# Reordering the tail of the spatial-gating loop on the Scalar and Vector engines, and the start of the PEER query/key-score pipeline on the Tensor and Scalar engines

A Trainium2 kernel in raw Bass, reviewed for correctness before it was run.

## The reference

~~~python
import math
import jax, jax.numpy as jnp
from jax import lax
import numpy as np
D_MODEL = 1024
BATCH = 1
SEQ = 256
DEPTH = 2
N_MIXERS = 2
HEAD_DIM = 64
N_Q_HEADS = D_MODEL // HEAD_DIM
N_KV_HEADS = N_Q_HEADS // 4
GQA_GROUP = N_Q_HEADS // N_KV_HEADS
WINDOW = 128
BLOCK = 128
REL_BUCKETS = 32
REL_MAX_DIST = 128
QKV_DIM = (N_Q_HEADS + 2 * N_KV_HEADS) * HEAD_DIM
CHUNK = 128
D_FFN_SG = 6 * D_MODEL
D_GATE = D_FFN_SG // 2
N_SG_GROUPS = 8
SG_GROUP_DIM = D_GATE // N_SG_GROUPS
N_KEYS = 128
N_EXPERTS = N_KEYS * N_KEYS
PEER_HEADS = 8
PEER_TOPK = 16
D_KEY = 256
D_HALF = D_KEY // 2
TOKEN_CHUNK = 128
NORM_EPS = 1e-6
LN_EPS = 1e-5
N_ATTN_LAYERS = (DEPTH + N_MIXERS - 1) // N_MIXERS
N_SG_LAYERS = DEPTH // N_MIXERS
kernel_name = "hybrid_swa_gmlp_peer_encoder"
def rms_norm(x, g):
    xf = x.astype(jnp.float32)
    y = xf * lax.rsqrt(jnp.mean(xf * xf, axis=-1, keepdims=True) + NORM_EPS)
    return (y * g.astype(jnp.float32)).astype(x.dtype)
def t5_bucket(rel):
    nb = REL_BUCKETS // 2
    max_exact = nb // 2
    ret = jnp.where(rel > 0, nb, 0)
    n = jnp.abs(rel)
    nf = jnp.maximum(n, 1).astype(jnp.float32)
    large = max_exact + (jnp.log(nf / max_exact) / math.log(REL_MAX_DIST / max_exact)
                         * (nb - max_exact)).astype(jnp.int32)
    large = jnp.minimum(large, nb - 1)
    return ret + jnp.where(n < max_exact, n, large)
def windowed_gqa_attention(h, w_in, w_out, sink, rel_table):
    B, S, _ = h.shape
    nb = S // BLOCK
    qkv = h @ w_in
    q, k, v = jnp.split(qkv, [N_Q_HEADS * HEAD_DIM, (N_Q_HEADS + N_KV_HEADS) * HEAD_DIM], axis=-1)
    q = q.reshape(B, nb, BLOCK, N_KV_HEADS, GQA_GROUP, HEAD_DIM) * (HEAD_DIM ** -0.5)
    k = k.reshape(B, S, N_KV_HEADS, HEAD_DIM)
    v = v.reshape(B, S, N_KV_HEADS, HEAD_DIM)
    pad = ((0, 0), (BLOCK, BLOCK), (0, 0), (0, 0))
    kp = jnp.pad(k, pad).reshape(B, nb + 2, BLOCK, N_KV_HEADS, HEAD_DIM)
    vp = jnp.pad(v, pad).reshape(B, nb + 2, BLOCK, N_KV_HEADS, HEAD_DIM)
    def band(t):
        return jnp.concatenate([t[:, :-2], t[:, 1:-1], t[:, 2:]], axis=2)
    kb, vb = band(kp), band(vp)
    qi = jnp.arange(BLOCK)[:, None]
    kj = jnp.arange(3 * BLOCK)[None, :]
    rel = kj - BLOCK - qi
    bias = rel_table[t5_bucket(rel)]
    bias = bias.astype(jnp.float32).transpose(2, 0, 1).reshape(N_KV_HEADS, GQA_GROUP, BLOCK, 3 * BLOCK)
    key_pos = (jnp.arange(nb)[:, None] - 1) * BLOCK + jnp.arange(3 * BLOCK)[None, :]
    valid = (jnp.abs(rel) <= WINDOW)[None] & ((key_pos >= 0) & (key_pos < S))[:, None, :]
    sink_f = sink.astype(jnp.float32).reshape(N_KV_HEADS, GQA_GROUP, 1, 1)
    def attend(args):
        qb, kb_, vb_, m = args
        s = jnp.einsum('bqhgd,bkhd->bhgqk', qb, kb_).astype(jnp.float32) + bias
        s = jnp.where(m, s, -jnp.inf)
        mx = jnp.maximum(jnp.max(s, axis=-1, keepdims=True), sink_f)
        p = jnp.exp(s - mx)
        denom = jnp.sum(p, axis=-1, keepdims=True) + jnp.exp(sink_f - mx)
        p = (p / denom).astype(vb_.dtype)
        return jnp.einsum('bhgqk,bkhd->bqhgd', p, vb_)
    out = lax.map(attend, (q.transpose(1, 0, 2, 3, 4, 5), kb.transpose(1, 0, 2, 3, 4),
                           vb.transpose(1, 0, 2, 3, 4), valid))
    out = out.transpose(1, 0, 2, 3, 4, 5).reshape(B, S, N_Q_HEADS * HEAD_DIM)
    return out @ w_out
def chunked_spatial_gating(h, w_in, ln_g, ln_b, w_sp, b_sp, w_out):
    B, S, _ = h.shape
    nc = S // CHUNK
    z = jax.nn.gelu(h @ w_in)
    u, v = jnp.split(z, 2, axis=-1)
    vf = v.astype(jnp.float32)
    mu = jnp.mean(vf, axis=-1, keepdims=True)
    var = jnp.mean(jnp.square(vf - mu), axis=-1, keepdims=True)
    v = ((vf - mu) * lax.rsqrt(var + LN_EPS) * ln_g.astype(jnp.float32)
         + ln_b.astype(jnp.float32)).astype(h.dtype)
    v = v.reshape(B, nc, CHUNK, N_SG_GROUPS, SG_GROUP_DIM)
    mixed = jnp.einsum('gpq,bcqgd->bcpgd', w_sp, v) + b_sp.T[None, None, :, :, None]
    gated = u * mixed.reshape(B, S, D_GATE)
    return gated @ w_out
def peer(h, w_query, sub_keys, expert_down, expert_up):
    B, S, D = h.shape
    T = B * S
    x = h.reshape(T, D)
    q = (x @ w_query).reshape(T, PEER_HEADS, 2, D_HALF)
    s = jnp.einsum('thcd,hckd->thck', q, sub_keys).astype(jnp.float32)
    s1, i1 = lax.top_k(s[:, :, 0], PEER_TOPK)
    s2, i2 = lax.top_k(s[:, :, 1], PEER_TOPK)
    cand = (s1[..., :, None] + s2[..., None, :]).reshape(T, PEER_HEADS, PEER_TOPK * PEER_TOPK)
    cidx = (i1[..., :, None] * N_KEYS + i2[..., None, :]).reshape(T, PEER_HEADS, PEER_TOPK * PEER_TOPK)
    top_s, pos = lax.top_k(cand, PEER_TOPK)
    idx = jnp.take_along_axis(cidx, pos, axis=-1)
    gate = jax.nn.softmax(top_s, axis=-1).astype(h.dtype)
    nch = T // TOKEN_CHUNK
    def experts(args):
        xc, ic, gc = args
        a = jax.nn.gelu(jnp.einsum('cd,chkd->chk', xc, expert_down[ic]))
        return jnp.einsum('chk,chkd->cd', a * gc, expert_up[ic])
    y = lax.map(experts, (x.reshape(nch, TOKEN_CHUNK, D),
                          idx.reshape(nch, TOKEN_CHUNK, PEER_HEADS, PEER_TOPK),
                          gate.reshape(nch, TOKEN_CHUNK, PEER_HEADS, PEER_TOPK)))
    return y.reshape(B, S, D)
def setup_inputs(seed: int = 0) -> dict:
    key = jax.random.key(seed)
    ks = jax.random.split(key, 20)
    nrm = jax.random.normal
    f32 = jnp.float32
    return {
        "x": nrm(ks[0], (BATCH, SEQ, D_MODEL), f32),
        "rel_table": 0.5 * nrm(ks[1], (REL_BUCKETS, N_Q_HEADS), f32),
        "mix_norm_g": 1.0 + 0.05 * nrm(ks[2], (DEPTH, D_MODEL), f32),
        "attn_w_in": nrm(ks[3], (N_ATTN_LAYERS, D_MODEL, QKV_DIM), f32) * D_MODEL ** -0.5,
        "attn_w_out": nrm(ks[4], (N_ATTN_LAYERS, N_Q_HEADS * HEAD_DIM, D_MODEL), f32) * (N_Q_HEADS * HEAD_DIM) ** -0.5,
        "attn_sink": 0.5 * nrm(ks[5], (N_ATTN_LAYERS, N_Q_HEADS), f32),
        "sg_w_in": nrm(ks[6], (N_SG_LAYERS, D_MODEL, D_FFN_SG), f32) * D_MODEL ** -0.5,
        "sg_ln_g": 1.0 + 0.05 * nrm(ks[7], (N_SG_LAYERS, D_GATE), f32),
        "sg_ln_b": 0.02 * nrm(ks[8], (N_SG_LAYERS, D_GATE), f32),
        "sg_w_spatial": nrm(ks[9], (N_SG_LAYERS, N_SG_GROUPS, CHUNK, CHUNK), f32) * CHUNK ** -0.5,
        "sg_b_spatial": 1.0 + 0.02 * nrm(ks[10], (N_SG_LAYERS, N_SG_GROUPS, CHUNK), f32),
        "sg_w_out": nrm(ks[11], (N_SG_LAYERS, D_GATE, D_MODEL), f32) * D_GATE ** -0.5,
        "ffn_norm_g": 1.0 + 0.05 * nrm(ks[12], (DEPTH, D_MODEL), f32),
        "peer_w_query": nrm(ks[13], (DEPTH, D_MODEL, PEER_HEADS * D_KEY), f32) * D_MODEL ** -0.5,
        "peer_sub_keys": nrm(ks[14], (DEPTH, PEER_HEADS, 2, N_KEYS, D_HALF), f32) * D_HALF ** -0.5,
        "peer_down": nrm(ks[15], (DEPTH, N_EXPERTS, D_MODEL), f32) * D_MODEL ** -0.5,
        "peer_up": nrm(ks[16], (DEPTH, N_EXPERTS, D_MODEL), f32) * PEER_HEADS ** -0.5,
        "final_norm_g": 1.0 + 0.05 * nrm(ks[17], (D_MODEL,), f32),
    }
def reference(x, rel_table, mix_norm_g, attn_w_in, attn_w_out, attn_sink, sg_w_in, sg_ln_g,
              sg_ln_b, sg_w_spatial, sg_b_spatial, sg_w_out, ffn_norm_g, peer_w_query,
              peer_sub_keys, peer_down, peer_up, final_norm_g):
    h = x
    for i in range(DEPTH):
        j = i // N_MIXERS
        hn = rms_norm(h, mix_norm_g[i])
        if i % N_MIXERS == 0:
            h = h + windowed_gqa_attention(hn, attn_w_in[j], attn_w_out[j], attn_sink[j], rel_table)
        else:
            h = h + chunked_spatial_gating(hn, sg_w_in[j], sg_ln_g[j], sg_ln_b[j],
                                           sg_w_spatial[j], sg_b_spatial[j], sg_w_out[j])
        h = h + peer(rms_norm(h, ffn_norm_g[i]), peer_w_query[i], peer_sub_keys[i],
                     peer_down[i], peer_up[i])
    return rms_norm(h, final_norm_g)
_drawn_inputs = setup_inputs
def setup_inputs(seed=0):
    import zlib
    import numpy as np
    out = dict(_drawn_inputs(seed))
    spreads = {}
    factors = {}
    for name, (base, spread) in spreads.items():
        noise = np.random.default_rng([zlib.crc32(name.encode()), seed]).standard_normal(out[name].shape)
        drawn = base * np.exp(spread * noise) if base else spread * noise
        out[name] = __import__('jax').numpy.asarray(drawn.astype(out[name].dtype))
    for name, factor in factors.items():
        out[name] = (out[name] * factor).astype(out[name].dtype)
    return out
~~~

## The kernel before

This version passed the check below.

Parts that the change does not touch are left out, as marked.

~~~python
from contextlib import ExitStack
import numpy as np
import concourse.bass as bass
from concourse import mybir
F32 = mybir.dt.float32
F32R = mybir.dt.float32r
BF16 = mybir.dt.bfloat16
U16 = mybir.dt.uint16
U32 = mybir.dt.uint32
ALU = mybir.AluOpType
ACT = mybir.ActivationFunctionType
AX = mybir.AxisListType
P = 128
D = 1024
T = 256
TT = T // P
KD = D // P
DEPTH = 2
HEADS, DH = 16, 64
PAIRS = HEADS // 2
KEYS = 3 * P
BUCKETS, MAX_DIST = 32, 128
FF = 3072
FT = FF // P
PH, TOPK, NK = 8, 16, 128
ITEMS = TT * PH
P1_BANKS = 4
WIDE, NARROW = 4, 4
CAND = WIDE * TOPK + (TOPK - WIDE) * NARROW
HALF = NK // 2
SLOT = 7
SLOTS_FROM = 2
FIRST_ITEMS = 3
ZERO_UNITS = 4
TURN_ORDER = (0, 2, 1, 3, 4, 6, 5, 7)
FILL = 16
START_FILL = 30
PACE_FROM = tuple(range(11, 139, 8))
G_TILES = 4
RMS_EPS, LN_EPS = 1e-6, 1e-5
MASKED = -1.0e30
LOWEST = -3.0e38
GROUP = 4
RAW = 4
SPLIT = 4
AHEAD = 2
ATTN_UNITS, SG_V_UNITS, SG_UNITS, QUERY_UNITS = 20, 24, 72, 16
MIX_UNITS = (ATTN_UNITS, SG_UNITS)
SG_LOADS = 16
MIX_P1 = (10, FT)
FIRST_HEADS = 4
MIX_OPERANDS = PAIRS + 2
# ... lines 53 to 56 left out
ROWS_OF_THREE = ((0, 6), (6, 11), (11, 16))
# ... lines 58 to 61 left out
PAIRED = ((0, 7, 4), (7, 14, 2), (14, 21, 0), (21, 32, 4))
# ... lines 63 to 72 left out
class Count:
    def __init__(self, sem):
        self.sem, self.base, self.n, self.i, self.per_pass = sem, 0, 0, 0, 0
    def loop(self, i, per_pass, start=0):
        assert self.per_pass == 0
        self.base, self.n, self.i, self.per_pass = self.base + self.n - start * per_pass, 0, i, per_pass
    def end(self, stop):
        assert self.n == self.per_pass, (self.n, self.per_pass)
        self.base, self.n, self.i, self.per_pass = self.base + stop * self.n, 0, 0, 0
# ... lines 82 to 86 left out
def build(nc, x, attn_units, sg_units, query_units, down_units, up_units, sub_keys, rel_table, bucket_map, sink,
          mix_g, final_g, ln_g, ln_b, w_spatial, b_spatial, out):
    h_kept = nc.dram_tensor("h_kept", (P, TT * D), F32, kind="Internal").ap()
    gates = [nc.dram_tensor(f"gates{n}", (NK, P, T), F32, kind="Internal").ap() for n in range(DEPTH)]
    bias_rows = nc.dram_tensor("bias_rows", (HEADS, 4 * P), F32, kind="Internal").ap()
    with ExitStack() as ctx:
        def sb(name, shape, dt=F32):
            return ctx.enter_context(nc.sbuf_tensor(name, shape, dt))
        def sem(name):
            return ctx.enter_context(nc.semaphore(name))
# ... lines 97 to 119 left out
        HI = HALF * T
        H_COLUMN = HALF + 48
        KEYS_COLUMN = HALF + 22
        SCORES_COLUMN = NK - 22
# ... lines 124 to 177 left out
        psum = ctx.enter_context(nc.psum_tensor("psum", [P, 8, 512], F32))
# ... lines 179 to 266 left out
        def _(sp):
# ... lines 268 to 286 left out
            for layer in range(DEPTH):
# ... lines 288 to 290 left out
                for c in range(GROUP):
# ... lines 292 to 294 left out
                    load(u["query"] + c, queries(0, c))
                stream(u["query"], QUERY_UNITS, queries, 1)
                stream(u["down"], NK, rows(down_units[layer]))
                def up_weights(c, i):
# ... lines 299 to 309 left out
                for c in range(GROUP):
                    sp.dma_start(g_t[c][:, P:T], gates[layer][c, :, P:T]).then_inc(g_second[c], 16)
                with sp.Fori(1, NK // GROUP) as i:
                    for c in range(GROUP):
                        up_weights(c, i)
# ... lines 315 to 321 left out
        def _(pool):
# ... lines 323 to 355 left out
            def scatter(layer):
                pool.wait_ge(zeroed, 16 * (layer + 1) * (NK // ZERO_UNITS))
                flat = bass.AP(gates[layer].tensor, 0, [[1, NK * P * T], [1, 1]])
                for m in range(ITEMS):
# ... lines 360 to 364 left out
                    for k in range(TOPK):
                        if k % 2 == 0:
                            pool.wait_ge(used, unit0[layer]["query"] + PACE_FROM[m] + k // 2)
                        pool.indirect_dma_start(flat, bass.IndirectOffsetOnAxis(address[:, TOPK * m + k:TOPK * m + k + 1], 0),
                                                whole[:, t, head, k:k + 1], None, element_offset=P * t
# ... lines 370 to 421 left out
        def _(act):
            def split_hi(n, i=0, group=GROUP):
                turns = group // RAW
                act.wait_ge(landed[n % RAW], i * (16 * turns) + 16 * (n // RAW + 1))
                if not (isinstance(i, int) and n < SPLIT):
                    act.wait_ge(used, i * group + (n - SPLIT + 1))
                act.copy(w_hi[n % SPLIT][:, :], raw[n % RAW][:, :]).then_inc(hi_done, 1)
# ... lines 429 to 455 left out
            for layer in range(DEPTH):
                u, p = unit0[layer], p10[layer]
                norm_parts(2 * layer)
                if layer == 0:
# ... lines 460 to 469 left out
                    def take_queries(j, unit, i=0):
                        act.wait_ge(used, i * GROUP + (unit + 1))
                        if j or not isinstance(i, int):
                            act.wait_ge(sc_done, i * 2 + j)
                        act.copy(q_back, p1[0].rearrange("p (b q) -> p b q", b=2)).then_inc(p1_read, 1)
# ... lines 475 to 480 left out
                    def take_turned(j, b, i=0):
                        act.wait_ge(pt_done, i * 4 + (2 * j + b + 1))
                        if not (j == 0 and isinstance(i, int)):
                            act.wait_ge(pv_done, i * 2 + j)
                        act.copy(prob_t[b][:, :, ::-1], psum[:, 5, :].rearrange("p (n q) -> p n q", n=4)
# ... lines 486 to 492 left out
                    def pair(j, i=0):
# ... lines 494 to 500 left out
                        take_turned(j, 1, i)
                        if not uw:
                            exponentials_of(j + 1, 1, i)
                        if uw:
# ... lines 505 to 518 left out
                    pair(1)
                    with act.Fori(0, 2) as i:
                        pair(2, i)
                        pair(3, i)
# ... lines 523 to 535 left out
                else:
                    def v_column(c):
                        act.wait_ge(used, u["mix"] + 4 * c + 4)
                        for t in range(TT):
                            act.activation(v_sg[:, t, 512 * c:512 * c + 512], psum[:, 2 * (c % 2) + t, :], ACT.Gelu_apprx_tanh
                                           ).then_inc(zv_read, 1)
                    for c in range(SG_V_UNITS // 4):
                        for n in range(4):
                            split_hi(u["mix"] + 4 * c + n + AHEAD)
                            if c and n == 0:
                                v_column(c - 1)
                    m = u["mix"] + SG_V_UNITS
                    split_hi(m + 2)
                    v_column(SG_V_UNITS // 4 - 1)
                    split_hi(m + 3)
                    def take_u(j, unit, i=0):
                        act.wait_ge(used, i * GROUP + (u["mix"] + unit + 1))
                        if not (j < 2 and isinstance(i, int)):
                            act.wait_ge(gated_done, i * 2 + (j - 1))
                        act.activation(u_t[j % 2], p1[j % 2], ACT.Gelu_apprx_tanh).then_inc(p1_read, 1)
                    def take_gated(j, i=0):
                        act.wait_ge(gated_done, i * 2 + (j + 1))
                        if not (j < 2 and isinstance(i, int)):
                            act.wait_ge(used, i * GROUP + (u["mix"] + sg_o(j - 2) + 1))
                        act.copy(l_hi[j % 2][:, :], gated[j % 2]).then_inc(l_hi_done, 1)
                    def tile(j, i=0):
                        if not (j == 1 and isinstance(i, int)):
                            split_hi(m + 2 * j + 2, i)
                        if j < FT - 1:
                            take_u(j + 1, sg_u(j + 1), i)
                        split_hi(m + 2 * j + 3, i)
                        take_gated(j, i)
                    take_u(0, sg_u(0))
                    split_hi(m + 4)
                    take_u(1, sg_u(1))
                    take_gated(0)
                    tile(1)
                    tile(2)
                    with act.Fori(0, (FT - 4) // 2) as i:
                        tile(3, i)
                        tile(4, i)
                    tile(FT - 1)
                squares_first(2 * layer + 1)
                squares_second(2 * layer + 1)
                norm_parts(2 * layer + 1)
                def exponentials(item):
                    act.wait_ge(shifted, ITEMS * layer + item + 1)
                    act.activation(vals[:, item % 2, :], top1[:, item % 2, :], ACT.Exp, bias=least[:, item % 2:item % 2 + 1],
                                   accum_out=sums[:, item % 2:item % 2 + 1]).then_inc(exp_done, 1)
                def names(item):
                    t, head = item % TT, item // TT
                    act.wait_ge(found, ITEMS * layer + item + 1)
                    act.activation(ids2[:, :, :], chosen.rearrange("p (k o) -> p k o", o=1).broadcast_to([P, TOPK, 2]),
                                   ACT.Copy, scale=1.0 / T)
                    act.activation(ids[:, t, head, :], chosen, ACT.Copy, scale=1.0 / T)
                    act.activation(address[:, TOPK * item:TOPK * item + TOPK], chosen, ACT.Identity, bias=token[:, 0:1]
                                   ).then_inc(named, 1)
                def take_scores(c):
                    act.wait_ge(s_done, QUERY_UNITS * layer + c + 1)
                    if c == 0:
                        act.wait_ge(h_stored, 16 * (layer + 1))
                    act.copy(scores.rearrange("p (h t) n -> p t h n", t=TT)[:, :, c // 2, NK * (c % 2):NK * (c % 2) + NK],
                             pg[c % 2][:, 0:T].rearrange("p (t n) -> p t n", t=TT)).then_inc(s_read, 1)
                for c in range(QUERY_UNITS):
                    split_hi(u["query"] + c + AHEAD)
                    act.wait_ge(used, u["query"] + c + 1)
                    half = T if c > 1 else 0
                    act.copy(q_p[c % 2], psum[:, 4 + c % 2, half:half + T]).then_inc(p1_read, 1)
                    if c:
                        take_scores(c - 1)
                    if c == 0:
                        act.preload_act_table(ACT.Exp)
                    if c == 5:
                        exponentials(0)
                    if c == 6:
                        names(0)
                    if c == 12:
                        exponentials(1)
                    if c == 13:
                        names(1)
                def evict(n):
                    act.wait_ge(used, u["down"] + n + 1)
                    half = T if paired(n) else 0
                    act.copy(acts[:, n, :], psum[:, 4 + n % P1_BANKS, half:half + T]).then_inc(p1_read, 1)
                searched = SLOTS_FROM + SLOT * (ITEMS - FIRST_ITEMS + 1)
                for n in range(searched):
                    split_hi(u["down"] + n + AHEAD)
                    item = (n - SLOTS_FROM) // SLOT + FIRST_ITEMS - 1
                    if n >= SLOTS_FROM and (n - SLOTS_FROM) % SLOT == 1:
                        names(item)
                    evict(n)
                    if n == 0:
                        take_scores(QUERY_UNITS - 1)
                    if n >= SLOTS_FROM and (n - SLOTS_FROM) % SLOT == 0:
                        exponentials(item)
                def operand_hi(n, i=0):
                    act.wait_ge(gated_up, i * GROUP + (NK * layer + n + 1))
                    act.wait_ge(used, i * GROUP + (u["up"] + n - 3))
                    act.copy(l_hi[n % GROUP][:, :].rearrange("p (o t) -> p o t", o=1),
# ... lines 635 to 667 left out
                act.wait_ge(summed, paired_until(NK) * (layer + 1))
                with act.Fori(1, NK // GROUP - 1) as i:
                    for c in range(GROUP):
                        split_hi(u["up"] + c + AHEAD, i)
# ... lines 672 to 685 left out
        def _(dve):
            own = Count(d)
            def step(ins):
                own.inc(ins)
                dve.wait_ge(d, own.value())
            def split_lo(n, i=0, group=GROUP):
                dve.wait_ge(hi_done, i * group + (n + 1))
                dve.tensor_tensor(w_lo[n % SPLIT][:, :], raw[n % RAW][:, :], w_hi[n % SPLIT][:, :].bitcast(F32),
# ... lines 694 to 752 left out
            for layer in range(DEPTH):
                u, p = unit0[layer], p10[layer]
                if layer == 0:
                    norm(0)
                    split_lo(0)
                    dve.wait_ge(const_landed, 32)
                norm_parts(2 * layer)
                if layer == 0:
                    step(dve.tensor_scalar(neg_sink, sink_in, -1.0, None, ALU.mult))
                    for n in range(1, 4 + AHEAD):
                        split_lo(n)
                    dve.wait_ge(bias_landed, 16)
                    def scores_of(j, i=0):
                        own_pair = neg_sink[:, bass.ds(i * 4 + 2 * j, 2)]
                        dve.wait_ge(sc_done, i * 2 + (j + 1))
                        for b in range(2):
                            pr = prob[j % 2][b]
                            if not (j < 2 and isinstance(i, int)):
                                dve.wait_ge(pt_done, i * 4 + (2 * j - 3 + b))
                            step(dve.scalar_tensor_tensor(
# ... lines 773 to 788 left out
                    def pair(j, i=0):
                        uq, uw = attention_units(j)
                        scores_of(j + 1, i)
                        split_lo(uq + AHEAD, i)
                        probabilities_of(j + 1, i)
                        if uw:
                            split_lo(uw + AHEAD, i)
                        dve.wait_ge(l_hi_done, i * 2 + (j + 1))
                        dve.tensor_tensor(l_lo[0][:, :], pv, l_hi[0][:, :].bitcast(F32), ALU.subtract
# ... lines 798 to 804 left out
                    probabilities_of(0, 0, (0,))
                    split_lo(4 + AHEAD)
                    probabilities_of(0, 0, (1,))
                    split_lo(5 + AHEAD)
                    pair(0)
                    dve.wait_ge(bias_rest, 16)
                    pair(1)
                    with dve.Fori(0, 2) as i:
                        own.loop(i, 20)
                        pair(2, i)
                        pair(3, i)
                        own.end(2)
                    scores_of(7)
                    probabilities_of(7, 0, (0,))
                    last_lo(6, 0)
                    probabilities_of(7, 0, (1,))
                    split_lo(17 + AHEAD)
                    last_lo(6, 1)
                    split_lo(18 + AHEAD)
                    last_lo(7, 0)
                    last_lo(7, 1)
                    split_lo(19 + AHEAD)
                else:
                    def v_column(c):
# ... lines 829 to 831 left out
                    for c in range(SG_V_UNITS // 4):
                        for n in range(4):
                            split_lo(u["mix"] + 4 * c + n + AHEAD)
                            if c and n == 0:
                                v_column(c - 1)
                    m = u["mix"] + SG_V_UNITS
                    split_lo(m + 2)
                    v_column(SG_V_UNITS // 4 - 1)
                    step(dve.memset(stat[:, 7, :], 0.0))
                    for t in range(TT):
                        step(dve.bn_aggr(stat[:, 3 + t, :], bn[:, t, :, :].rearrange("p n s -> p (n s)")))
                    dve.tensor_scalar(stat[:, 0, :], stat[:, 3:5, 1], LN_EPS, None, ALU.add).then_inc(ms_done, 1)
                    split_lo(m + 3)
                    dve.wait_ge(rstd_done, 7)
                    step(dve.scalar_tensor_tensor(out=stat[:, 5, :], in0=stat[:, 3:5, 0], scalar=-1.0, in1=stat[:, 1, :],
                                                  op0=ALU.mult, op1=ALU.mult))
                    dve.wait_ge(sg_landed, 16 * SG_LOADS)
                    def centre_v(j, i=0):
                        s = j % 2
                        for t in range(TT):
                            ins = dve.tensor_scalar(v_cent[s][:, t, :], v_sg[:, t, bass.ds(i * 256 + P * j, P)],
                                                    stat[:, 1, t:t + 1], stat[:, 5, t:t + 1], ALU.mult, ALU.add)
                        own.inc(ins)
                        return own.value()
                    def scale_v(j, centred, i=0):
                        s = j % 2
                        gb = g_bc[:, bass.ds(i * 256 + P * j, P)]
                        bb = b_bc[:, bass.ds(i * 256 + P * j, P)]
                        dve.wait_ge(d, centred)
                        step(dve.tensor_tensor(v_cent[s], v_cent[s], gb.rearrange("p (o f) -> p o f", o=1).broadcast_to([P, TT, P]), ALU.mult))
                        if not (j < 2 and isinstance(i, int)):
                            dve.wait_ge(mixed, i * 2 + (j - 1))
                        dve.tensor_tensor(v_norm[s], v_cent[s], bb.rearrange("p (o f) -> p o f", o=1).broadcast_to([P, TT, P]), ALU.add
                                          ).then_inc(vn_done, 1)
                    def gate_u(j, i=0):
                        s = j % 2
                        dve.wait_ge(mixed, i * 2 + (j + 1))
                        if not (j < 2 and isinstance(i, int)):
                            dve.wait_ge(l_hi_done, i * 2 + (l0[1]["mix"] + j - 1))
                        step(dve.tensor_tensor(gated[s].rearrange("p (c q) -> p c q", c=TT),
                                               pg[s][:, 0:T].rearrange("p (c q) -> p c q", c=TT),
                                               bsp[:, bass.ds(i * 2 + j, 1), :].broadcast_to([P, TT, P]), ALU.add))
                        dve.wait_ge(p1_read, i * 2 + (p["mix"] + j + 1))
                        dve.tensor_tensor(gated[s], gated[s], u_t[s], ALU.mult).then_inc(gated_done, 1)
                    def gated_lo(j, i=0):
                        s = j % 2
                        dve.wait_ge(l_hi_done, i * 2 + (l0[1]["mix"] + j + 1))
                        dve.tensor_tensor(l_lo[s][:, :], gated[s], l_hi[s][:, :].bitcast(F32), ALU.subtract
                                          ).then_inc(l_lo_done, 1)
                    def tile(j, i=0):
                        last = j == FT - 1
                        split_lo(m + 2 * j + 2, i)
                        gate_u(j, i)
                        if not last:
                            centred = centre_v(j + 1, i)
                        gated_lo(j, i)
                        if not last:
                            scale_v(j + 1, centred, i)
                        split_lo(m + 2 * j + 3, i)
                    scale_v(0, centre_v(0))
                    centred = centre_v(1)
                    gate_u(0)
                    scale_v(1, centred)
                    gated_lo(0)
                    tile(1)
                    tile(2)
                    with dve.Fori(0, (FT - 4) // 2) as i:
                        own.loop(i, 6)
                        tile(3, i)
                        tile(4, i)
                        own.end((FT - 4) // 2)
                    tile(FT - 1)
                for t in range(TT):
                    residual(2 * layer, t, u["query"])
                norm(2 * layer + 1)
                norm_parts(2 * layer + 1)
                def mark(ins):
                    own.inc(ins)
                    return own.value()
                def after(m):
                    dve.wait_ge(d, m)
                    dve.sem_inc(passed, 1)
                sides = range(2)
                def sides_first(item):
                    dve.wait_ge(s_read, QUERY_UNITS * layer + 2 * (item // TT) + 2)
                    dve.sem_inc(passed, 1)
                    for s in sides:
                        ins = dve.max(top2[:, item % 2, s, 0:8], scores[:, item, s * NK:s * NK + NK])
                    return mark(ins)
                def sides_places(item, m):
                    after(m)
                    for s in sides:
                        dve.max_index(idx2[:, item % 3, s, 0:8], top2[:, item % 2, s, 0:8], scores[:, item, s * NK:s * NK + NK])
                    for s in sides:
                        ins = dve.match_replace(scores[:, item, s * NK:s * NK + NK], top2[:, item % 2, s, 0:8],
                                                scores[:, item, s * NK:s * NK + NK], LOWEST)
                    return mark(ins)
                def sides_second(item, m):
                    after(m)
                    for s in sides:
                        ins = dve.max(top2[:, item % 2, s, 8:16], scores[:, item, s * NK:s * NK + NK])
                    return mark(ins)
# ... lines 934 to 1040 left out
                def query_sum(c):
                    dve.wait_ge(p1_read, p["query"] + c + 1)
                    dve.tensor_tensor(q_p[c % 2], p1[c % 2], q_p[c % 2], ALU.add).then_inc(q_summed, 1)
                for c in range(QUERY_UNITS + 1):
                    if c < QUERY_UNITS:
                        split_lo_halves(u["query"] + c + AHEAD)
                    if c == 2:
                        a = sides_first(0)
# ... lines 1049 to 1101 left out
                    if c == 16:
# ... lines 1103 to 1105 left out
                        a = sides_first(3)
                    if 1 < c < QUERY_UNITS:
                        query_sum(c)
                def sum_of(n):
# ... lines 1110 to 1225 left out
                operand_lo(4)
                split_lo(u["up"] + 5)
                with dve.Fori(1, NK // GROUP - 1) as i:
                    for c in range(GROUP):
                        gate(c + 2, i)
                        operand_lo(c + 1, i)
                        split_lo(u["up"] + c + AHEAD, i)
                gate(NK - 2)
                operand_lo(NK - 3)
                split_lo(u["up"] + NK - 2)
                gate(NK - 1)
                operand_lo(NK - 2)
                split_lo(u["up"] + NK - 1)
                operand_lo(NK - 1)
                dve.wait_ge(h_landed, 16 * TT * (layer + 1))
# ... lines 1241 to 1243 left out
                if layer < DEPTH - 1:
                    split_lo(u["up"] + NK)
                    rooted(z, 0)
                    to_scaled(0)
# ... lines 1248 to 1253 left out
                if layer < DEPTH - 1:
                    split_lo(u["up"] + NK + 1)
                    rooted(z, 1)
                    to_scaled(1)
# ... lines 1258 to 1261 left out
        def _(pe):
# ... lines 1263 to 1266 left out
            def transposed(n, bank, read, i=0, group=GROUP, norm=None, amid=None):
                s = n % SPLIT
                pe.wait_ge(lo_done, i * group + (n + 1))
                if read is not None:
                    pe.wait_ge(p1_read, read)
                for at, k in enumerate(TURN_ORDER):
                    if norm is not None:
                        pe.wait_ge(xl_done, KD * norm + at + 1)
                    if amid and at == 3:
# ... lines 1276 to 1279 left out
            def first_two(n, reads, norm):
                for at, k in enumerate(TURN_ORDER):
                    pe.wait_ge(xl_done, KD * norm + at + 1)
                    for bank in range(2):
# ... lines 1284 to 1289 left out
                        if at == KD - 1:
                            ins.then_inc(used, 1)
            def pairs(n, bank, read, i):
                s = n % SPLIT
                pe.wait_ge(hi_done, i * GROUP + (n + 1))
# ... lines 1295 to 1301 left out
                ins.then_inc(used, 1)
            def tile_rows(n, s_l, t, first, last):
                s = n % SPLIT
                tok = slice(t * P, t * P + P)
                for b in range(2):
                    col = slice(512 * b, 512 * b + 512)
                    ins = three(psum[:, 2 * t + b, :], l_hi[s_l][:, tok], l_lo[s_l][:, tok], w_hi[s][:, col], w_lo[s][:, col],
                                first, last)
                    if last and 2 * t + b < 3:
                        ins.then_inc(y_done, 1)
                return ins
            def rows(n, s_l, operands, first, last, i=0, group=GROUP):
                pe.wait_ge(lo_done, i * group + (n + 1))
                pe.wait_ge(l_lo_done, operands)
                tile_rows(n, s_l, 0, first, last)
                tile_rows(n, s_l, 1, first, last).then_inc(used, 1)
            def fill(bank):
                for k in range(FILL):
# ... lines 1320 to 1338 left out
            for layer in range(DEPTH):
                u, p = unit0[layer], p10[layer]
                norm_turn(2 * layer)
                if layer == 0:
# ... lines 1343 to 1356 left out
                    def scores_of(j, i=0):
                        pe.wait_ge(p1_read, i * 2 + (j + 3))
                        if not (j == 0 and isinstance(i, int)):
                            pe.wait_ge(nm_done, i * 4 + 2 * j)
                        for b in range(2):
# ... lines 1362 to 1366 left out
                    def turn(j, b, i=0):
                        pe.wait_ge(p_done, i * 4 + (2 * j + b + 1))
                        if not (j == 0 and b == 0 and isinstance(i, int)):
                            pe.wait_ge(pt_read, i * 4 + (2 * j + b))
                        for hd in range(2):
# ... lines 1372 to 1376 left out
                    def pair(j, i=0):
                        uq, uw = attention_units(j)
                        scores_of(j + 1, i)
                        turn(j, 0, i)
                        if not (j == 0 and isinstance(i, int)):
                            pe.wait_ge(l_lo_done, i * 2 + j)
                        transposed(uq, 0, i * 2 + (j + 4), i)
# ... lines 1384 to 1398 left out
                    pair(1)
                    with pe.Fori(0, 2) as i:
                        pair(2, i)
                        pair(3, i)
                    def last_values(j, b):
# ... lines 1404 to 1409 left out
                        ins.then_inc(pv_done, 1)
                    def last_rows(n, t, operands, last):
                        pe.wait_ge(l_lo_done, operands)
                        ins = tile_rows(n, 0, t, False, last)
                        if t:
                            ins.then_inc(used, 1)
# ... lines 1416 to 1434 left out
                else:
                    def v_columns(i):
                        for c in range(2):
                            for n in range(4):
# ... lines 1439 to 1448 left out
                                ins.then_inc(used, 1)
                            if c == 0 and not isinstance(i, int):
                                pe.wait_ge(zv_read, i * 4)
                            if c == 1:
                                pe.wait_ge(zv_read, i * 4 + 2)
                    v_columns(0)
                    with pe.Fori(1, SG_V_UNITS // 8) as i:
                        v_columns(i)
                    m = u["mix"] + SG_V_UNITS
                    def mix(j, i=0):
                        pe.wait_ge(vn_done, i * 2 + (j + 1))
                        if not (j < 2 and isinstance(i, int)):
                            pe.wait_ge(gated_done, i * 2 + (j - 1))
                        for t in range(TT):
                            ins = pe.matmul(pg[j % 2][:, t * P:t * P + P], v_norm[j % 2][:, t, :],
                                            wsp[:, bass.ds(i * 2 + j, 1), :].rearrange("p o q -> p (o q)"), start=True, stop=True)
                        ins.then_inc(mixed, 1)
                    def tile(j, i=0):
                        if j < FT - 1:
                            transposed(u["mix"] + sg_u(j + 1), (j + 1) % 2, (p["mix"] + j) + i * 2, i,
                                       amid=(lambda: mix(0)) if j == 1 and isinstance(i, int) else None)
                        mix(j, i)
                        rows(u["mix"] + sg_o(j - 1), (j - 1) % 2, i * 2 + (l0[1]["mix"] + j), j == 1, False, i)
                    pe.wait_ge(sg_landed, 16 * SG_LOADS)
                    transposed(m, 0, p["mix"] - 1)
                    transposed(m + 1, 1, p["mix"])
                    tile(1)
                    tile(2)
                    with pe.Fori(0, (FT - 4) // 2) as i:
                        tile(3, i)
                        tile(4, i)
                    tile(FT - 1)
                    rows(u["mix"] + sg_o(FT - 1), (FT - 1) % 2, l0[1]["mix"] + FT, False, True)
                norm_turn(2 * layer + 1)
                def against_keys(c):
                    if c > 1:
                        pe.wait_ge(q_summed, (QUERY_UNITS - 2) * layer + c - 1)
                    else:
                        pe.wait_ge(p1_read, p["query"] + c + 1)
                    if layer or c >= 2:
                        pe.wait_ge(s_read, QUERY_UNITS * layer + c - 1)
                    for t in range(TT):
                        ins = pe.matmul(pg[c % 2][:, t * P:t * P + P], q_p[c % 2][:, t * P:t * P + P], keys_t[:, c, :],
                                        start=True, stop=True)
                    ins.then_inc(s_done, 1)
                first_two(u["query"], (p["query"] - 1, p["query"]), 2 * layer + 1)
                for c in range(1, QUERY_UNITS):
                    if c > 3:
                        pe.wait_ge(q_summed, (QUERY_UNITS - 2) * layer + c - 3)
                    if c > 1:
                        pairs(u["query"] + c, c % 2, p["query"] + c - 1, 0)
                    if c == 1:
                        pe.wait_ge(keys_landed, 16 * (layer + 1))
                    against_keys(c - 1)
                def column(g, c, i=0):
                    n = g * GROUP + c
                    if n >= GROUP and paired(n - GROUP):
                        each = paired_until(n) - paired_until(n - GROUP)
                        pe.wait_ge(summed, i * each + (paired_until(NK) * layer + paired_until(n - GROUP + 1)))
                    read = i * GROUP + (p["down"] + n + 1 - P1_BANKS)
                    if paired(n):
                        pairs(u["down"] + n, c, read, i)
                    else:
                        transposed(u["down"] + n, c, read, i)
                pe.wait_ge(q_summed, (QUERY_UNITS - 2) * layer + QUERY_UNITS - 3)
                column(0, 0)
                against_keys(QUERY_UNITS - 1)
                for n in range(1, NK):
                    if n == 2:
                        pe.wait_ge(s_read, QUERY_UNITS * (layer + 1))
                    column(n // GROUP, n % GROUP)
                o0 = l0[layer]["up"]
                for c in range(GROUP):
                    pe.wait_ge(lo_done, u["up"] + c + 1)
                    pe.wait_ge(l_lo_first, GROUP * layer + c + 1)
                    tile_rows(u["up"] + c, c, 0, c == 0, False)
                for c in range(GROUP):
                    pe.wait_ge(l_lo_done, o0 + c + 1)
                    tile_rows(u["up"] + c, c, 1, c == 0, False).then_inc(used, 1)
                with pe.Fori(1, NK // GROUP - 1) as i:
                    for c in range(GROUP):
                        rows(u["up"] + c, c, i * GROUP + (o0 + c + 1), False, False, i)
                for c in range(NK - GROUP, NK):
                    pe.wait_ge(lo_done, u["up"] + c + 1)
# ... lines 1533 to 1551 left out
def kernel(x, rel_table, mix_norm_g, attn_w_in, attn_w_out, attn_sink, sg_w_in, sg_ln_g, sg_ln_b, sg_w_spatial,
           sg_b_spatial, sg_w_out, ffn_norm_g, peer_w_query, peer_sub_keys, peer_down, peer_up, final_norm_g):
    import concourse.bacc as bacc
    from concourse.bass_utils import run_bass_kernel_spmd
    order = [8 * (j % 2) + 4 * s + j // 2 for j in range(PAIRS) for s in range(2)]
# ... lines 1557 to 1567 left out
    sv = sg_in[:, FF:].reshape(4, 2, P, 6, 512).transpose(3, 0, 2, 1, 4).reshape(SG_V_UNITS, P, D)
    so = sg_out.reshape(FT, P, D)
    sg = list(sv) + [None] * (2 * FT)
    for j in range(FT):
        sg[sg_u(j)], sg[sg_o(j)] = su[j], so[j]
    mix_g, ffn_g = np.asarray(mix_norm_g), np.asarray(ffn_norm_g)
# ... lines 1574 to 1590 left out
    for layer in range(DEPTH):
        arrays[f"query{layer}"] = columns(np.asarray(peer_w_query)[layer])
        arrays[f"down{layer}"] = (np.asarray(peer_down)[layer].reshape(NK, NK, KD, P).transpose(1, 3, 2, 0)
                                  .reshape(NK, P, D))
# ... lines 1595 to 1597 left out
    for name, a in arrays.items():
        given["in_" + name] = np.ascontiguousarray(a)
        aps[name] = nc.dram_tensor("in_" + name, a.shape, F32, kind="ExternalInput").ap()
    out = nc.dram_tensor("out", (T, D), F32, kind="ExternalOutput").ap()
    build(nc, aps["x"], aps["attn_units"], aps["sg_units"], [aps[f"query{n}"] for n in range(DEPTH)],
          [aps[f"down{n}"] for n in range(DEPTH)], [aps[f"up{n}"] for n in range(DEPTH)], aps["sub_keys"],
          aps["rel_table"], aps["bucket_map"], aps["sink"], aps["gains"], aps["final_g"], aps["ln_g"],
# ... lines 1605 to 1608 left out
~~~

## The change

The change shortens two phase boundaries. At the end of spatial gating the Vector engine normalises the last v tile before gating tile 22, so that `mix(23)` can start earlier. The split of the second query unit's weights on the Scalar engine, and that of the first query unit's weights on the Vector engine, move behind the last gated operands. At the start of the query phase the Tensor engine runs `pairs` for unit 2 before it scores units 0 and 1 against the keys, and the Scalar engine takes those two score tiles together at `c == 2`, so neither engine stalls on the key load or on the first copies.

~~~diff
--- before.py
+++ after.py
@@ -562,10 +562,12 @@
                         if not (j == 1 and isinstance(i, int)):
                             split_hi(m + 2 * j + 2, i)
                         if j < FT - 1:
                             take_u(j + 1, sg_u(j + 1), i)
-                        split_hi(m + 2 * j + 3, i)
+                            split_hi(m + 2 * j + 3, i)
                         take_gated(j, i)
+                        if j == FT - 1:
+                            split_hi(m + 2 * j + 3)
                     take_u(0, sg_u(0))
                     split_hi(m + 4)
                     take_u(1, sg_u(1))
                     take_gated(0)
@@ -600,9 +602,11 @@
                     split_hi(u["query"] + c + AHEAD)
                     act.wait_ge(used, u["query"] + c + 1)
                     half = T if c > 1 else 0
                     act.copy(q_p[c % 2], psum[:, 4 + c % 2, half:half + T]).then_inc(p1_read, 1)
-                    if c:
+                    if c == 2:
+                        take_scores(0)
+                    if c > 1:
                         take_scores(c - 1)
                     if c == 0:
                         act.preload_act_table(ACT.Exp)
                     if c == 5:
@@ -878,30 +882,39 @@
                         dve.wait_ge(l_hi_done, i * 2 + (l0[1]["mix"] + j + 1))
                         dve.tensor_tensor(l_lo[s][:, :], gated[s], l_hi[s][:, :].bitcast(F32), ALU.subtract
                                           ).then_inc(l_lo_done, 1)
                     def tile(j, i=0):
-                        last = j == FT - 1
                         split_lo(m + 2 * j + 2, i)
                         gate_u(j, i)
-                        if not last:
-                            centred = centre_v(j + 1, i)
+                        centred = centre_v(j + 1, i)
                         gated_lo(j, i)
-                        if not last:
-                            scale_v(j + 1, centred, i)
+                        scale_v(j + 1, centred, i)
                         split_lo(m + 2 * j + 3, i)
+                    def last_tiles():
+                        j = FT - 2
+                        split_lo(m + 2 * j + 2)
+                        scale_v(j + 1, centre_v(j + 1))
+                        gate_u(j)
+                        gated_lo(j)
+                        split_lo(m + 2 * j + 3)
+                        gate_u(j + 1)
+                        gated_lo(j + 1)
+                        split_lo(m + 2 * j + 4)
+                        split_lo(m + 2 * j + 5)
                     scale_v(0, centre_v(0))
                     centred = centre_v(1)
                     gate_u(0)
                     scale_v(1, centred)
                     gated_lo(0)
                     tile(1)
                     tile(2)
-                    with dve.Fori(0, (FT - 4) // 2) as i:
+                    with dve.Fori(0, (FT - 4) // 2 - 1) as i:
                         own.loop(i, 6)
                         tile(3, i)
                         tile(4, i)
-                        own.end((FT - 4) // 2)
-                    tile(FT - 1)
+                        own.end((FT - 4) // 2 - 1)
+                    tile(FT - 3)
+                    last_tiles()
                 for t in range(TT):
                     residual(2 * layer, t, u["query"])
                 norm(2 * layer + 1)
                 norm_parts(2 * layer + 1)
@@ -1491,15 +1504,15 @@
                         ins = pe.matmul(pg[c % 2][:, t * P:t * P + P], q_p[c % 2][:, t * P:t * P + P], keys_t[:, c, :],
                                         start=True, stop=True)
                     ins.then_inc(s_done, 1)
                 first_two(u["query"], (p["query"] - 1, p["query"]), 2 * layer + 1)
-                for c in range(1, QUERY_UNITS):
+                for c in range(2, QUERY_UNITS):
                     if c > 3:
                         pe.wait_ge(q_summed, (QUERY_UNITS - 2) * layer + c - 3)
-                    if c > 1:
-                        pairs(u["query"] + c, c % 2, p["query"] + c - 1, 0)
-                    if c == 1:
+                    pairs(u["query"] + c, c % 2, p["query"] + c - 1, 0)
+                    if c == 2:
                         pe.wait_ge(keys_landed, 16 * (layer + 1))
+                        against_keys(0)
                     against_keys(c - 1)
                 def column(g, c, i=0):
                     n = g * GROUP + c
                     if n >= GROUP and paired(n - GROUP):
~~~

## The check

The check is the build for the chip, then a run in the instruction-level simulator with its race detector on. The run must end, and the outputs must be finite and agree with the reference within bounds. The ways it can end:

A. it passes
B. a data race: two accesses to the same memory (SBUF, PSUM or DRAM) that nothing orders, a PSUM bank conflict among them
C. a semaphore race: a wait that different increments can meet, or an increment or clear that is not ordered with a wait and can change what the wait sees
D. deadlock or hang: instructions wait on each other for ever, whether the build finds the cycle, the simulator stops, or the run times out
E. NaN or inf turns up in an output or on the way
F. wrong values: finite, but they differ from the reference by more than the check allows
G. a read of memory that was never written or still holds another tile's data, or an access out of bounds
H. the build refuses the kernel: no space, an operand or instruction that the hardware rules do not allow, or a check of the builder such as low-precision accumulation
I. the chip stops the program with an error

## The review, before the run

**Query phase, `q_p[0]` (highest risk).** `q_p` has two buffers, indexed `c % 2`, so units 0 and 2 share `q_p[0]`. ACT writes it with `act.copy(q_p[c % 2], psum[:, 4 + c % 2, half:half + T])`. PE reads it in `against_keys(c)` as the stationary operand. The copy of unit c may start only after `against_keys(c - 2)` has finished.

Before the change no explicit wait stated this. The order came from `take_scores(c - 2)` in ACT's iteration c-1, which waits for `s_done >= QUERY_UNITS * layer + c - 1`. For c = 2 that was `take_scores(0)` at c = 1, ahead of the copy.

After the change, ACT runs:
- c = 0: copy 0.
- c = 1: copy 1, with no `take_scores`.
- c = 2: `split_hi(query+4)`, wait `used >= query+3`, copy 2 into `q_p[0]`, and only then `take_scores(0)` and `take_scores(1)`.

PE runs `first_two`, `pairs(query+2)`, the `keys_landed` wait, `against_keys(0)`, `against_keys(1)`. The increment that brings `used` to query+3 comes from `pairs(query+2)`, which now stands in front of `against_keys(0)`. So copy 2 is released before the matmuls that read unit 0 from `q_p[0]`.

The other waits before copy 2 do not help. `split_hi(query+4)` needs its landed weights and `used >= query+1`. Neither follows `s_done >= 1`. As the Trainium skill's "Trainium Architecture — The Big Picture" says, engines run in parallel unless a semaphore links them. ACT's write of `q_p[0]` is therefore unordered with PE's read in `against_keys(0)`. This happens in layer 0 already and again in layer 1. If the copy wins, unit 0's scores come from half of unit 2's query.

The DVE write of `q_p[0]` in `query_sum(2)` is safe. It follows `sides_first(0)`, which waits for `s_read` of 2. Copy 3 into `q_p[1]` is safe too, because `take_scores(1)` now precedes it.

**Query phase, progress.** `pairs(query+2)` needs p1_read up to `p["query"] + 1`, which copy 0 gives. `against_keys(0)` and `(1)` need copies 0 and 1. ACT's two `take_scores` calls then raise `s_read` to 2 and release DVE. There is no cycle, and s_done and s_read totals stay at 16 per layer.

**PSUM.** `column(0, 2)` uses bank 6 after waiting for s_read, and the pipelined `pg[c % 2]` use fits banks 6 and 7. `mix(23)` may now overlap `gate_u(22)`, but they use `pg[1]` and `pg[0]`, separate banks.

**Spatial-gating tail, DVE.**
- The loop has 9 trips covering tiles 3 to 20; `tile(21)` and `last_tiles` cover 21, 22 and 23. `own` gains 3 per tile, 6 per pass, and `own.end(9)` matches the loop bound.
- `v_cent[1]`: `centre_v(23)` follows `gate_u(21)`, whose wait for `mixed >= 22` implies `scale_v(21)` has finished.
- `v_norm[1]`: `scale_v(23)` waits for `mixed >= 22`, so `mix(21)` has read it.
- `pg[1]`: `mix(23)` waits for `gated_done >= 22`, so `gate_u(21)` has read it.
- `l_lo[0]`: `gated_lo(22)` waits for `take_gated(22)`, which waits for `sg_o(20)` to be used.

**Spatial-gating tail, split order.** ACT's order is m+46, 47, 48, 49, and DVE's is the same, so the counts in `hi_done` and `lo_done` still name the right unit. ACT's m+48 needs unit m+44 used, which PE does in `tile(22)`. `take_gated(23)` needs `gate_u(23)`, which needs `mix(23)`, whose vn_done comes from the earlier `scale_v(23)`. No cycle.

**Shapes, indices, numerics.** `bass.ds` with plain integers was already used at the ends. Arithmetic is unchanged apart from order.

The least trustworthy place is ACT's copy at `c == 2` with `take_scores(0)` placed behind it.

Chances: A 4%, B 89%, C 1%, D 2%, E 0.5%, F 3%, G 0.3%, H 0.1%, I 0.1%.

Forecast: B.

## The result

The version failed with a data race.

~~~text
RaceCondition: Single-core race (core 0)
WRITE(big) without proper synchronization with prior op READ(big) which is PE instruction #688, but this WRITE is only synchronized with PE instructions through #687.
Prior Instruction I-10779 :  PE Matmult wait:S[p1_read]>=11 out=[dt.float32@psum_set+3072:[[4096, 128], [1, 128]]] in=[dt.float32@big_set+22016:[[32768, 128], [1, 128]], dt.float32@big_set+16384:[[32768, 128], [1, 128]]] start_tensor_calc=True stop_tensor_calc=True tile_size=(128, 128) tile_position=(0, 0) 
Current Instruction I-2965 : ACT TensorCopy wait:S[used]>=23 out=[dt.float32@big_set+16384:[[32768, 128], [1, 256]]] in=[dt.float32@psum_set+2304:[[4096, 128], [1, 256]]]  update:S[p1_read]++1
~~~

## The repair

A later version passed the same check. Against the failing version:

~~~diff
--- before.py
+++ after.py
@@ -596,21 +596,21 @@
                     act.wait_ge(s_done, QUERY_UNITS * layer + c + 1)
                     if c == 0:
                         act.wait_ge(h_stored, 16 * (layer + 1))
                     act.copy(scores.rearrange("p (h t) n -> p t h n", t=TT)[:, :, c // 2, NK * (c % 2):NK * (c % 2) + NK],
                              pg[c % 2][:, 0:T].rearrange("p (t n) -> p t n", t=TT)).then_inc(s_read, 1)
                 for c in range(QUERY_UNITS):
                     split_hi(u["query"] + c + AHEAD)
                     act.wait_ge(used, u["query"] + c + 1)
                     half = T if c > 1 else 0
-                    act.copy(q_p[c % 2], psum[:, 4 + c % 2, half:half + T]).then_inc(p1_read, 1)
                     if c == 2:
                         take_scores(0)
+                    act.copy(q_p[c % 2], psum[:, 4 + c % 2, half:half + T]).then_inc(p1_read, 1)
                     if c > 1:
                         take_scores(c - 1)
                     if c == 0:
                         act.preload_act_table(ACT.Exp)
                     if c == 5:
                         exponentials(0)
                     if c == 6:
                         names(0)
                     if c == 12:
~~~

## Why

**The fault.** Units 0 and 2 share `q_p[0]`, because the buffer index is `c % 2`. Two edits together removed the order between PE reading unit 0 and ACT overwriting it with unit 2.

Before the change, ACT ran `if c: take_scores(c - 1)` after its copy. At c = 1 this was `take_scores(0)`, which waits for `s_done` of at least 1 in layer 0. That increment comes from the last matmul of `against_keys(0)`. The copy at c = 2 came later in ACT's stream, so it could not pass that read. The copy's own wait on `used` covered the read as well, because `against_keys(0)` stood before `pairs` for unit 2 in PE's stream.

The change moved `take_scores(0)` to c == 2, behind the copy. It also moved `against_keys(0)` behind `pairs(u["query"] + c, ...)` for c = 2 on PE. What still holds copy 2 back is `act.wait_ge(used, u["query"] + c + 1)`. The increment that meets it comes from `pairs`, which now precedes `against_keys(0)`.

**The message, counted.**
- `ATTN_UNITS` is 20. The writer's `wait:S[used]>=23` equals 20 + c + 1 with c = 2 in layer 0.
- Its source `psum_set+2304` is 4 × 512 + 256. That is bank 4, upper half, as `half = T if c > 1` gives for c = 2.
- Its output is 256 columns at `big_set+16384`, which is `q_p[0]`.
- The reader's `wait:S[p1_read]>=11` equals p["query"] + 0 + 1 with p["query"] = 10, the layer-0 value in `MIX_P1`. Its output `psum_set+3072` is 6 × 512, the start of bank 6.
- The reader takes 128 columns at the same `big_set+16384`. It is the t = 0 matmul of `against_keys(0)`.

The tool says the write is synchronized through PE #687 and the read is #688. That fits #687 being the last matmul of `pairs` for unit 2 if the `keys_landed` wait between the two is not counted; the end of `pairs` and the tool's numbering are not shown in full.

**The repair.** It moves `if c == 2: take_scores(0)` in front of the copy. ACT now waits for `s_done` from `against_keys(0)` before it writes `q_p[0]`. This is a real cure: the semaphore is raised by the last reader of the buffer, and ACT waits for it earlier in its own stream.

It makes no cycle. `against_keys(0)` needs copy 0, and `pairs` for unit 2 needs p1_read of `p["query"] + 1`, which is copy 0 as well. Copy 3 into `q_p[1]` was already ordered, because `take_scores(1)` runs at c = 2 after copy 2. From c = 3 on, the old pattern holds.

The repair is one moved pair of lines. It leaves the PE reorder and the whole spatial-gating tail as the change wrote them, and that version passed. So the spatial-gating edits were not the cause, and the PE reorder made the race together with ACT's late `take_scores(0)`, not by itself.

**Not settled.** The checker stopped in layer 0. Layer 1 has the same missing order by the code, but no run shows it. No run shows whether the values would actually have been wrong.

## On a chip

Yes, it could do harm: if ACT's copy lands before PE has read `q_p[0]`, unit 0's key scores are computed from unit 2's data, and nothing in the kernel would catch it. This rests on the code and on the skill page "Trainium Architecture — The Big Picture", which calls unsynchronised access to the same memory by two engines a real hazard. How often the copy would win is not shown; a late `keys_landed` would widen the window.

## The review in hindsight

The review was right in letter and in place. The deciding step was to ask which increment releases copy 2: "The increment that brings `used` to query+3 comes from `pairs(query+2)`, which now stands in front of `against_keys(0)`." It then checked that the remaining wait, in `split_hi`, did not follow `s_done`, and separated the safe copy 3 from the unsafe copy 2. The tool's two operands match that pair of instructions.

It also recovered one of the two orders that the old code had: `take_scores(c - 2)` in the preceding iteration. It did not name the other: in the old PE stream `against_keys(c - 2)` stood before `pairs` for unit c, so the copy's wait on `used` covered the read too. Its wording that "no explicit wait stated this" is therefore loose, since one wait stood inside `take_scores` and the other directly in front of the copy. Its statement that the race also occurs in layer 1 follows from the code but was not run.

## What to carry to other kernels

When a wait is moved, list every buffer that it protected, not only the data it was written for. Here a wait for scores also ordered the reuse of a two-deep operand buffer by a later copy. When a producer's work is moved ahead of a consumer's on one engine, recheck each semaphore that the moved work raises, since a wait on it no longer covers the work that now comes after. For a buffer indexed `c % 2`, find the wait that proves the reader of c - 2 has finished before the write of c, and treat the first trips apart from the steady ones.
